# A change to a kernel

A Trainium2 kernel in Tile for eight cores. Each change is traced through the code before it is run; then its result is given, and at the end why.

## The reference

~~~python
import math
import jax, jax.numpy as jnp
from jax import lax
import numpy as np
D_MODEL = 1024
BATCH = 1
SEQ = 1024
DEPTH = 1
ATTN_WIDTH = D_MODEL // 2
ATTN_HEAD_DIM = 64
ATTN_QK_DIM = ATTN_HEAD_DIM // 2
ATTN_HEADS = ATTN_WIDTH // ATTN_HEAD_DIM
POOL_WIDTH = D_MODEL // 4
POOL_WINDOWS = (2, 4, 8, 16)
POOL_GROUPS = len(POOL_WINDOWS)
POOL_GROUP_DIM = POOL_WIDTH // POOL_GROUPS
CONV_WIDTH = D_MODEL // 4
CONV_GROUPS = 4
CONV_K = 3
MIX_WIDTH = ATTN_WIDTH + POOL_WIDTH + CONV_WIDTH
IN_WIDTH = 3 * ATTN_WIDTH + POOL_WIDTH + 3 * CONV_WIDTH
D_FF = ((8 * D_MODEL // 3 + 255) // 256) * 256
Q_BLOCK = 128
EPS = 1e-6
kernel_name = "hymba_style_diffattn_pool_shortconv_encoder"
def rmsnorm(x, g):
    xf = x.astype(jnp.float32)
    y = xf * lax.rsqrt(jnp.mean(xf * xf, axis=-1, keepdims=True) + EPS)
    return (y * g.astype(jnp.float32)).astype(x.dtype)
def alibi_slopes(n_heads):
    return jnp.asarray(np.array([2.0 ** (-8.0 * (h + 1) / n_heads) for h in range(n_heads)], dtype=np.float32))
def diff_attention(q, k, v, lam, slopes):
    b_, s_ = q.shape[0], q.shape[1]
    nblk = s_ // Q_BLOCK
    scale = ATTN_QK_DIM ** -0.5
    qb = q.reshape(b_, nblk, Q_BLOCK, ATTN_HEADS, 2, ATTN_QK_DIM).transpose(1, 0, 2, 3, 4, 5)
    kpos = jnp.arange(s_)
    def one_block(args):
        qi, blk = args
        qpos = blk * Q_BLOCK + jnp.arange(Q_BLOCK)
        dist = jnp.abs(qpos[:, None] - kpos[None, :]).astype(jnp.float32)
        bias = -slopes[:, None, None] * dist[None]
        s = jnp.einsum('bqhpd,bkhpd->bphqk', qi, k).astype(jnp.float32) * scale + bias
        p = jax.nn.softmax(s, axis=-1)
        w = p[:, 0] - lam * p[:, 1]
        return jnp.einsum('bhqk,bkhd->bqhd', w.astype(v.dtype), v)
    out = lax.map(one_block, (qb, jnp.arange(nblk)))
    return out.transpose(1, 0, 2, 3, 4).reshape(b_, s_, ATTN_HEADS, ATTN_HEAD_DIM)
def multiscale_pool(u, w_pool, pool_scale):
    b_, s_, _ = u.shape
    uf = u.astype(jnp.float32)
    csum = jnp.concatenate([jnp.zeros((b_, 1, POOL_WIDTH), jnp.float32), jnp.cumsum(uf, axis=1)], axis=1)
    t = jnp.arange(s_)
    pooled = []
    for g, w in enumerate(POOL_WINDOWS):
        cg = csum[..., g * POOL_GROUP_DIM:(g + 1) * POOL_GROUP_DIM]
        lo = jnp.clip(t - w // 2, 0, s_)
        hi = jnp.clip(t + w - w // 2, 0, s_)
        total = jnp.take(cg, hi, axis=1) - jnp.take(cg, lo, axis=1)
        cnt = (hi - lo).astype(jnp.float32)
        pooled.append(total / cnt[None, :, None])
    pooled = jnp.stack(pooled, axis=2)
    diff = pooled - uf.reshape(b_, s_, POOL_GROUPS, POOL_GROUP_DIM)
    mixed = jnp.einsum('bsgc,gcd->bsgd', diff, w_pool.astype(jnp.float32))
    return (mixed.reshape(b_, s_, POOL_WIDTH) * pool_scale.astype(jnp.float32)).astype(u.dtype)
def short_gated_conv(b_gate, c_gate, xh, conv_w):
    u = c_gate * xh
    up = jnp.pad(u, ((0, 0), (1, 1), (0, 0)))
    y = conv_w[0] * up[:, :-2] + conv_w[1] * up[:, 1:-1] + conv_w[2] * up[:, 2:]
    return b_gate * y
def modulate(h, shift, scale):
    return h * (1.0 + scale[:, None, :]) + shift[:, None, :]
def setup_float32(seed: int = 0) -> dict:
    key = jax.random.key(0)
    ks = jax.random.split(key, 20)
    f32 = jnp.float32
    n = lambda k, shape, s: jax.random.normal(k, shape, f32) * s
    return {
        "x": n(ks[0], (BATCH, SEQ, D_MODEL), 1.0),
        "c": n(ks[1], (BATCH, D_MODEL), 1.0),
        "w_ada": n(ks[2], (DEPTH, D_MODEL, 6 * D_MODEL), D_MODEL ** -0.5),
        "b_ada": n(ks[3], (DEPTH, 6 * D_MODEL), 0.02),
        "g_mix": 1.0 + n(ks[4], (DEPTH, D_MODEL), 0.1),
        "w_in": n(ks[5], (DEPTH, D_MODEL, IN_WIDTH), D_MODEL ** -0.5),
        "lambda_q1": n(ks[6], (DEPTH, ATTN_QK_DIM), 0.1),
        "lambda_k1": n(ks[7], (DEPTH, ATTN_QK_DIM), 0.1),
        "lambda_q2": n(ks[8], (DEPTH, ATTN_QK_DIM), 0.1),
        "lambda_k2": n(ks[9], (DEPTH, ATTN_QK_DIM), 0.1),
        "g_subln": 1.0 + n(ks[10], (DEPTH, ATTN_WIDTH), 0.1),
        "w_pool": n(ks[11], (DEPTH, POOL_GROUPS, POOL_GROUP_DIM, POOL_GROUP_DIM), POOL_GROUP_DIM ** -0.5),
        "pool_scale": 1.0 + n(ks[12], (DEPTH, POOL_WIDTH), 0.1),
        "conv_w": n(ks[13], (DEPTH, CONV_K, CONV_WIDTH), 0.5),
        "w_out": n(ks[14], (DEPTH, MIX_WIDTH, D_MODEL), MIX_WIDTH ** -0.5),
        "g_ffn": 1.0 + n(ks[15], (DEPTH, D_MODEL), 0.1),
        "w_gate_up": n(ks[16], (DEPTH, D_MODEL, 2 * D_FF), D_MODEL ** -0.5),
        "w_down": n(ks[17], (DEPTH, D_FF, D_MODEL), D_FF ** -0.5),
        "g_final": 1.0 + n(ks[18], (D_MODEL,), 0.1),
    }
def reference_float32(x, c, w_ada, b_ada, g_mix, w_in, lambda_q1, lambda_k1, lambda_q2, lambda_k2,
              g_subln, w_pool, pool_scale, conv_w, w_out, g_ffn, w_gate_up, w_down, g_final):
    b_, s_, _ = x.shape
    slopes = alibi_slopes(ATTN_HEADS)
    c_act = jax.nn.silu(c)
    o_q, o_k, o_v = ATTN_WIDTH, 2 * ATTN_WIDTH, 3 * ATTN_WIDTH
    o_p = o_v + POOL_WIDTH
    o_b, o_c = o_p + CONV_WIDTH, o_p + 2 * CONV_WIDTH
    for l in range(DEPTH):
        mod = c_act @ w_ada[l] + b_ada[l]
        sh1, sc1, gt1, sh2, sc2, gt2 = jnp.split(mod, 6, axis=-1)
        h = modulate(rmsnorm(x, g_mix[l]), sh1, sc1)
        proj = h @ w_in[l]
        q = proj[..., :o_q].reshape(b_, s_, ATTN_HEADS, 2, ATTN_QK_DIM)
        k = proj[..., o_q:o_k].reshape(b_, s_, ATTN_HEADS, 2, ATTN_QK_DIM)
        v = proj[..., o_k:o_v].reshape(b_, s_, ATTN_HEADS, ATTN_HEAD_DIM)
        u_pool = proj[..., o_v:o_p]
        b_gate, c_gate, x_conv = proj[..., o_p:o_b], proj[..., o_b:o_c], proj[..., o_c:]
        lambda_init = 0.8 - 0.6 * math.exp(-0.3 * l)
        lam = (jnp.exp(jnp.sum(lambda_q1[l].astype(jnp.float32) * lambda_k1[l].astype(jnp.float32)))
               - jnp.exp(jnp.sum(lambda_q2[l].astype(jnp.float32) * lambda_k2[l].astype(jnp.float32)))
               + lambda_init)
        attn = diff_attention(q, k, v, lam, slopes)
        attn = rmsnorm(attn, g_subln[l].reshape(ATTN_HEADS, ATTN_HEAD_DIM)) * (1.0 - lambda_init)
        y_a = attn.reshape(b_, s_, ATTN_WIDTH)
        y_b = multiscale_pool(u_pool, w_pool[l], pool_scale[l])
        y_c = short_gated_conv(b_gate, c_gate, x_conv, conv_w[l])
        mixed = jnp.concatenate([y_a, y_b, y_c], axis=-1) @ w_out[l]
        x = x + gt1[:, None, :] * mixed
        h = modulate(rmsnorm(x, g_ffn[l]), sh2, sc2)
        gate, up = jnp.split(h @ w_gate_up[l], 2, axis=-1)
        x = x + gt2[:, None, :] * ((jax.nn.silu(gate) * up) @ w_down[l])
    return rmsnorm(x, g_final)
_drawn_inputs = setup_float32
def setup_float32(seed=0):
    import zlib
    import numpy as np
    out = dict(_drawn_inputs(seed))
    spreads = {}
    factors = {'lambda_q1': 8.0, 'lambda_k1': 8.0, 'lambda_q2': 6.15, 'lambda_k2': 8.0}
    for name, (base, spread) in spreads.items():
        noise = np.random.default_rng([zlib.crc32(name.encode()), seed]).standard_normal(out[name].shape)
        drawn = base * np.exp(spread * noise) if base else spread * noise
        out[name] = __import__('jax').numpy.asarray(drawn.astype(out[name].dtype))
    for name, factor in factors.items():
        out[name] = (out[name] * factor).astype(out[name].dtype)
    return out
def setup_inputs():
    return {k: jnp.asarray(v).astype(jnp.bfloat16) for k, v in setup_float32(0).items()}
def reference(**inputs):
    out = reference_float32(**{k: v.astype(jnp.float32) for k, v in inputs.items()})
    return jax.tree.map(lambda v: v.astype(jnp.bfloat16), out)
~~~

## The kernel

This version passes the check below. Parts that the changes do not touch are left out, as marked.

~~~python
import contextlib
import numpy as np
import ml_dtypes
from concourse import bass, mybir
from concourse.libnrt import PhysicalAddress, logical_to_physical_core_id
from concourse.replica_groups import get_dma_mask_from_physical
BF = mybir.dt.bfloat16
F32 = mybir.dt.float32
AF = mybir.ActivationFunctionType
ALU = mybir.AluOpType
AX = mybir.AxisListType
ds = bass.ds
EPS = 1e-6
LAMBDA_INIT = 0.2
QSCALE = 32 ** -0.5
GROUPS = [list(range(8))]
A8 = ("core_a", "core_b", "hbm")
def input_shard_spec():
    return {
        "x": (None, A8, None),
        "c": (None, A8),
        "w_ada": (None, A8, None),
        "g_subln": (None, A8),
    }
def _tables():
# ... lines 26 to 32 left out
    for h in range(8):
# ... lines 34 to 43 left out
        t = h * 128 + np.arange(128)
        for g, w in enumerate((2, 4, 8, 16)):
            lo = np.clip(t - w // 2, 0, 1024)
            hi = np.clip(t + w - w // 2, 0, 1024)
            b = 64 * (g % 2)
            edge[h, b:b + 64, 2 + 128 * (g // 2):130 + 128 * (g // 2)] = 1.0 / (hi - lo)
    return dict(
        aug=aug.astype(bf), ct=ct.astype(bf),
        ident=np.eye(128).astype(bf), edge=edge.astype(np.float32),
    )
def kernel(tc, ins, outs):
    with contextlib.ExitStack() as es:
        _body(tc, ins, outs, es)
def _body(tc, ins, outs, es):
    nc = tc.nc
    T = {k: nc.inline_tensor(v, name="tab_" + k) for k, v in _tables().items()}
# ... lines 60 to 62 left out
    PE, ACT, DVE, POOL, SP = nc.tensor, nc.scalar, nc.vector, nc.gpsimd, nc.sync
    SYNC = mybir.DependencyInfo(mybir.DependencyClass.Sync, mybir.DependencyReason.DATA)
    per = es.enter_context(tc.sbuf_pool(name="per", bufs=1))
# ... lines 66 to 69 left out
    mid = es.enter_context(tc.sbuf_pool(name="mid", bufs=1, side="right"))
    wpo = es.enter_context(tc.sbuf_pool(name="wpo", bufs=1, side="right"))
    attn = contextlib.ExitStack()
    at_ = attn.enter_context(tc.sbuf_pool(name="at_", bufs=1, side="right"))
    es.enter_context(tc.manual_schedule())
    ACT.preload_act_table_set("natural_log_exp_and_others")
    wz = per.tile([128, 512], BF, name="wz")
    DVE.memset(wz[:], 0.0)
    xo = per.tile([128, 1024], BF, name="xo")
    SP.dma_start(out=xo[:], in_=x)
    crow = per.tile([1, 128], BF, name="crow")
    SP.dma_start(out=crow[:], in_=ins["c"][:, :])
    ident = per.tile([128, 128], BF, name="ident")
    SP.dma_start(out=ident[:], in_=T["ident"][:, :])
    wa = ea.tile([128, 48, 128], BF, name="wa")
    adav = w_ada.rearrange("p (m c) -> p m c", c=128)
    SP.dma_start(out=wa[:, 0:16, :], in_=adav[:, 0:16, :])
    pid = SP.partition_id()
    pid_g = POOL.partition_id()
    G = ea.tile([128, 2, 10, 512], BF, name="G")
# ... lines 90 to 93 left out
    sm = per.tile([72, 128], BF, name="sm")
# ... lines 95 to 97 left out
    wbd = mid.tile([128, 2, 128], BF, name="wbd")
    POOL.memset(wbd[:], 0.0)
    QK = at_.tile([128, 4, 1024], BF, name="QK")
    DVE.memset(QK[:].rearrange("p a b -> p (a b)").bitcast(F32), 0.0)
    wr = ea.tile([128, 8, 192], BF, name="wr")
    for s in range(3):
        SP.dma_start(out=wr[:, :, s * 64:(s + 1) * 64],
                     in_=w_in[:, ds(pid * 64 + s * 512, 64)].rearrange("(j p) c -> p j c", p=128))
    for p in range(2):
        SP.dma_start(out=QK[64 + 32 * p:69 + 32 * p, p:p + 3], in_=T["aug"][ds(pid, 1), :, p:p + 3, :].rearrange("o a b c -> (o a) b c"))
    CT = at_.tile([128, 128], BF, name="CT")
    SP.dma_start(out=CT[:], in_=T["ct"][ds(pid, 1)].rearrange("o a c -> (o a) c"))
    lv = per.tile([128, 4, 32], BF, name="lv")
    for i, nm in enumerate(("lambda_q1", "lambda_k1", "lambda_q2", "lambda_k2")):
        SP.dma_start(out=lv[:, i, :], in_=ins[nm][0].partition_broadcast(128))
    gb = per.tile([128, 64], BF, name="gb")
    SP.dma_start(out=gb[:], in_=ins["g_subln"][0].partition_broadcast(128))
    edge = mid.tile([128, 258], F32, name="edge")
    SP.dma_start(out=edge[:], in_=T["edge"][ds(pid, 1)].rearrange("o a b -> (o a) b"))
    for g in range(4):
        b = 64 * (g % 2)
        SP.dma_start(out=wbd[b:b + 64, g // 2, b:b + 64], in_=ins["w_pool"][0, g])
    bulk, issued = [], []
    wpc = wpo.tile([128, 8, 1024], BF, name="wpc", offset=0)
    wo = wpo.tile([128, 8, 1024], BF, name="wo", offset=16384)
    NT = [(i * 512, 512) for i in range(5)] + [(2560, 256)]
    NF = len(NT)
    gsrc = w_gu.rearrange("(j p) c -> p j c", p=128)
    wg, wd = {}, {}
    for h in range(2):
        bulk.append(lambda h=h: SP.dma_start(out=wpc[:, 4 * h:4 * h + 4, :], in_=w_in[512 * h:512 * h + 512, 1536:2560].rearrange("(j p) c -> p j c", p=128)))
    for h in range(2):
        bulk.append(lambda h=h: SP.dma_start(out=wa[:, 16 + 16 * h:32 + 16 * h, :], in_=adav[:, 16 + 16 * h:32 + 16 * h, :]))
    for h in range(2):
        bulk.append(lambda h=h: SP.dma_start(out=wo[:, 4 * h:4 * h + 4, :], in_=w_out[512 * h:512 * h + 512, :].rearrange("(j p) c -> p j c", p=128)))
    def q_gu(pool, i):
        def go(b, h):
            o, n = NT[i]
            if i not in wg:
                wg[i] = pool().tile([128, 2, 8, n], BF, name=f"wg{i}")
            return SP.dma_start(out=wg[i][:, b, 4 * h:4 * h + 4], in_=gsrc[:, 4 * h:4 * h + 4, 2816 * b + o:2816 * b + o + n])
        for b in range(2):
            for h in range(2):
                bulk.append(lambda b=b, h=h: go(b, h))
    def q_dn(i):
        def go(h):
            o, n = NT[i]
            nj = n // 128
            if i not in wd:
                wd[i] = (pools["late1"].tile([128, nj, 1024], BF, name=f"wd{i}") if i < 4 else
                         wpo.tile([128, nj, 1024], BF, name=f"wd{i}", offset=20480 + 8192 * (i - 4)))
            s = slice(h * nj // 2, (h + 1) * nj // 2)
            return SP.dma_start(out=wd[i][:, s], in_=w_dn[o + s.start * 128:o + s.stop * 128, :].rearrange("(j p) c -> p j c", p=128))
        for h in range(2):
            bulk.append(lambda h=h: go(h))
    pools = {}
    for i in range(NF):
        q_gu((lambda: wts) if i < 4 else (lambda: pools["late2"]) if i == 4 else (lambda: pools["late1"]), i)
        if i > 0:
            q_dn(i - 1)
    q_dn(NF - 1)
    gfb = per.tile([128, 1024], BF, name="gfb")
    bulk.append(lambda: SP.dma_start(out=gfb[:], in_=ins["g_final"][:].partition_broadcast(128)))
    def pump(n, after=None):
        for _ in range(min(n, len(bulk))):
            d = bulk.pop(0)()
            if len(issued) >= 3:
                tc.add_manual_dep(d.ins, issued[-3].ins.name, SYNC, reason="pace")
            if after is not None:
                tc.add_manual_dep(d.ins, after.ins.name, SYNC, reason="gate")
                after = None
            issued.append(d)
    eps = per.tile([128, 1], F32, name="eps")
    DVE.memset(eps[:], EPS)
    one11 = per.tile([1, 1], BF, name="one11")
    DVE.memset(one11[:], 1.0)
    vaug = at_.tile([128, 8, 2, 65], BF, name="vaug")
    DVE.memset(vaug[:, :, :, 64:65], 1.0)
    def rsqrt(dst, ss, n, tag):
        ln = wk.tile([128, dst.shape[1]], F32, name="ln", tag="ln" + tag)
        ACT.activation(out=ln[:], in_=ss, func=AF.Ln, bias=eps[:], scale=1.0 / n)
        return ACT.activation(out=dst, in_=ln[:], func=AF.Exp, scale=-0.5)
    xoT = per.tile([128, 8, 128], BF, name="xoT")
    madA = ea.tile([128, 8, 16], F32, name="madA")
    madB = per.tile([128, 8, 32], F32, name="madB")
    mpA = per.tile([128, 16], F32, name="mpA")
    mpB = per.tile([128, 32], F32, name="mpB")
    smT = per.tile([128, 72], F32, name="smT")
    modsA = per.tile([128, 16], F32, name="modsA")
    modsB = per.tile([128, 32], F32, name="modsB")
    A1 = per.tile([128, 8], F32, name="A1")
    A2 = per.tile([128, 8], F32, name="A2")
    sh1b = per.tile([128, 8], BF, name="sh1b")
    ps = es.enter_context(tc.psum_pool(name="ps", bufs=1))
    BK = 2048
    pst = ps.tile([128, 512], F32, name="pst", offset=0)
    tp = [ps.tile([128, 4, 128], BF, name=f"tp{a}", offset=(1 + a) * BK) for a in range(2)]
    smp = ps.tile([128, 72], BF, name="smp", offset=3 * BK)
    pq = [ps.tile([128, 512], F32, name=f"pq{h}", offset=(4 + h) * BK) for h in range(2)]
    pvb = ps.tile([128, 64], F32, name="pvb", offset=3 * BK)
    pv = ps.tile([128, 8, 64], F32, name="pv", offset=7 * BK)
    def warm(pt, n):
        for _ in range(n):
            PE.matmul(pt[:], lhsT=wz[:, 0:128], rhs=wz[:], start=True, stop=True)
    dmy = ps.tile([128, 512], F32, name="dmy", offset=6 * BK)
    warm(dmy, 5)
    PE.matmul(pst[:, 0:1], lhsT=crow[:], rhs=one11[:], start=True, stop=True)
    warm(dmy, 2)
    ce = per.tile([128, 1], F32, name="ce")
    cact = per.tile([128, 1], BF, name="cact")
    ss = per.tile([128, 2], F32, name="ss")
    sst = per.tile([128, 1], F32, name="sst")
    rs = per.tile([128, 1], F32, name="rs")
    junk = wk.tile([128, 1024], BF, name="junk", bufs=1)
    xs = wk.tile([128, 1024], BF, name="xs", bufs=1)
    ACT.activation(out=junk[:, 0:512], in_=xo[:, 0:512], func=AF.Square, accum_out=ss[:, 0:1])
    DVE.scalar_tensor_tensor(out=junk[:, 512:1024], in0=xo[:, 512:1024], scalar=1.0, in1=xo[:, 512:1024],
                             op0=ALU.mult, op1=ALU.mult, accum_out=ss[:, 1:2])
    DVE.tensor_tensor(out=sst[:], in0=ss[:, 0:1], in1=ss[:, 1:2], op=ALU.add)
    rsqrt(rs[:], sst[:], 1024, "x")
    ACT.activation(out=ce[:], in_=pst[:, 0:1], func=AF.Exp, scale=-1.0)
    for h in range(2):
        DVE.tensor_scalar(out=xs[:, h * 512:(h + 1) * 512], in0=xo[:, h * 512:(h + 1) * 512], scalar1=rs[:], scalar2=None, op0=ALU.mult)
    DVE.tensor_scalar(out=ce[:], in0=ce[:], scalar1=1.0, scalar2=None, op0=ALU.add)
    DVE.reciprocal(out=ce[:], in_=ce[:])
    DVE.tensor_tensor(out=cact[:], in0=pst[:, 0:1], in1=ce[:], op=ALU.mult)
    for j in range(8):
        PE.transpose(out=tp[j // 4][:, j % 4, :], in_=xs[:, j * 128:(j + 1) * 128], identity=ident[:])
    for m in range(16):
        PE.matmul(pst[:, 16 + m:17 + m], lhsT=wa[:, m, :], rhs=cact[:], start=True, stop=True)
    warm(dmy, 2)
    PE.transpose(out=smp[:], in_=sm[:], identity=ident[0:72, 0:72])
    warm(dmy, 3)
    DVE.tensor_copy(out=xoT[:, 0:4, :], in_=tp[0][:])
    ACT.copy(out=xoT[:, 4:8, :], in_=tp[1][:])
    DVE.tensor_copy(out=mpA[:], in_=pst[:, 16:32])
    ACT.copy(out=smT[:], in_=smp[:])
    with tc.collective(replica_groups=GROUPS, shared_outs=[madA[:], G[:, 0, 1:9, :], G[:, 1, 1:9, 0:256], G[:, 1, 1:9, 256:512]], sems=4) as cc:
# ... lines 236 to 244 left out
        cc.wait_inc(s3, i3, acquire=[G[:, 1, 1:9, 256:512]])
    DVE.tensor_reduce(out=modsA[:], in_=madA[:].rearrange("p r m -> p m r"), axis=AX.X, op=ALU.add)
    DVE.tensor_tensor(out=modsA[:], in0=modsA[:], in1=smT[:, 0:16], op=ALU.add)
    DVE.scalar_tensor_tensor(out=A1[:], in0=modsA[:, 8:16], scalar=1.0, in1=smT[:, 48:56], op0=ALU.add, op1=ALU.mult)
    gate = DVE.tensor_copy(out=sh1b[:], in_=modsA[:, 0:8])
    pump(7, after=gate)
    ws = ea.tile([128, 8, 192], BF, name="ws")
    for j in range(8):
        if j % 5 < 3:
            DVE.tensor_scalar(out=ws[:, j, :], in0=wr[:, j, :], scalar1=A1[:, j:j + 1], scalar2=None, op0=ALU.mult)
        else:
            ACT.activation(out=ws[:, j, :], in_=wr[:, j, :], func=AF.Copy, scale=A1[:, j:j + 1])
    for j in range(8):
        PE.matmul(pst[:, 64:65], lhsT=wr[:, j, 0:128], rhs=sh1b[:, j:j + 1], start=(j == 0), stop=(j == 7))
    for j in range(8):
        PE.matmul(pvb[:], lhsT=sh1b[:, j:j + 1].to_broadcast([128, 128]), rhs=wr[:, j, 128:192], start=(j == 0), stop=(j == 7))
    warm(dmy, 2)
    qkb = per.tile([128, 1], F32, name="qkb")
    qkbs = per.tile([128, 1], F32, name="qkbs")
    vb = per.tile([128, 64], F32, name="vb")
    DVE.tensor_copy(out=qkb[:], in_=pst[:, 64:65])
    DVE.tensor_scalar(out=qkbs[:], in0=qkb[:], scalar1=QSCALE, scalar2=None, op0=ALU.mult)
    DVE.tensor_copy(out=vb[:], in_=pvb[:])
    hown = mid.tile([128, 8, 144], BF, name="hown")
    for j in range(8):
        DVE.tensor_scalar(out=hown[:, j, 8:136], in0=xoT[:, j, :], scalar1=A1[:, j:j + 1], scalar2=modsA[:, j:j + 1],
                          op0=ALU.mult, op1=ALU.add)
    lp = per.tile([128, 2, 32], F32, name="lp")
    ls = per.tile([128, 2], F32, name="ls")
    neglam = per.tile([128, 1], F32, name="neglam")
    gbs = per.tile([128, 64], F32, name="gbs")
    lv2 = lv[:].rearrange("p (a b) f -> p a b f", b=2)
    DVE.tensor_tensor(out=lp[:], in0=lv2[:, :, 0, :], in1=lv2[:, :, 1, :], op=ALU.mult)
    DVE.tensor_reduce(out=ls[:], in_=lp[:], axis=AX.X, op=ALU.add)
    def qk(j0, j1, h):
        for j in range(j0, j1):
            last = PE.matmul(pq[h][:], lhsT=ws[:, j, 0:128], rhs=Gv[:, j // 4, 1 + 4 * h:5 + 4 * h, j % 4, :],
                             start=(j == 0), stop=(j == 7), skip_group_check=True)
        return last
# ... lines 284 to 289 left out
    halo = mid.tile([128, 8, 2, 8], BF, name="halo")
# ... lines 291 to 300 left out
    for h in (1, 0):
# ... lines 302 to 306 left out
        for p in range(2):
            R = slice(32 * p, 32 * p + 32)
# ... lines 309 to 312 left out
    DVE.scalar_tensor_tensor(out=neglam[:], in0=ls[:, 1:2], scalar=-LAMBDA_INIT, in1=ls[:, 0:1],
                             op0=ALU.add, op1=ALU.subtract)
    DVE.scalar_tensor_tensor(out=vb[:], in0=vb[:], scalar=neglam[:], in1=vb[:], op0=ALU.mult, op1=ALU.add)
    DVE.tensor_scalar(out=gbs[:], in0=gb[:], scalar1=1.0 - LAMBDA_INIT, scalar2=None, op0=ALU.mult)
    def vproj(i0, i1):
        for i in range(i0, i1):
            for j in range(8):
                PE.matmul(pv[:, i, :], lhsT=Gv[:, j // 4, 1 + i, j % 4, :], rhs=ws[:, j, 128:192],
                          start=(j == 0), stop=(j == 7))
    asend = per.tile([128, 8, 64], BF, name="asend")
    arecv = per.tile([128, 8, 64], BF, name="arecv")
    mixT = per.tile([128, 8, 128], BF, name="mixT")
    gt1b = per.tile([128, 1024], BF, name="gt1b")
    gt2b = per.tile([128, 1024], BF, name="gt2b")
    AT = at_.tile([128, 8, 64], F32, name="AT")
    asq = per.tile([128, 8], F32, name="asq")
    ars = per.tile([128, 8], F32, name="ars")
    mT = per.tile([32, 128], BF, name="mT")
    up = mid.tile([128, 2, 144], F32, name="up")
    cv = mid.tile([128, 2, 3, 144], F32, name="cv")
    yc = mid.tile([128, 2, 128], F32, name="yc")
    Stiles = {}
    red = {}
    PT = {}
    def S(t, p, h):
        qt = 7 - t
        if (t, p, h) not in Stiles:
            Stiles[t, p, h] = ps.tile([128, 512], F32, name="S", offset=0, bufs=4)
        s = Stiles[t, p, h]
        qs = slice(qt * 128, (qt + 1) * 128)
        a, b = h * 512, (h + 1) * 512
        d0, d1 = qt * 128, (qt + 1) * 128
        if a < d0:
            e = min(b, d0)
            PE.matmul(s[:, 0:e - a], lhsT=QK[:, 3 * p, qs], rhs=QK[:, 1, a:e], start=True, stop=True)
        if b > d1:
            z = max(a, d1)
            PE.matmul(s[:, z - a:512], lhsT=QK[:, 3 * p, qs], rhs=QK[:, 2, z:b], start=True, stop=True)
        if a <= d0 < b:
            PE.matmul(s[:, d0 - a:d1 - a], lhsT=QK[:, 3 * p, qs], rhs=QK[:, 1, d0:d1], start=True, stop=False)
            PE.matmul(s[:, d0 - a:d1 - a], lhsT=CT[:], rhs=ident[:], start=False, stop=True)
    def mx(t, p, h):
        if t not in red:
            red[t] = wk.tile([128, 2, 2], F32, name="red")
        DVE.tensor_reduce(out=red[t][:, p, h:h + 1], in_=Stiles.pop((t, p, h))[:], axis=AX.X, op=ALU.max)
    nms = {}
    def nmax(t, p0=0, p1=2):
        if t not in nms:
            nms[t] = wk.tile([128, 2], BF, name="nm")
        DVE.tensor_reduce(out=nms[t][:, p0:p1], in_=red[t][:, p0:p1, :], axis=AX.X, op=ALU.max, negate=True)
    OB = {}
    def ob():
        if not OB:
            OB[0] = ps.tile([128, 512], F32, name="OB", offset=6 * BK)
        return OB[0]
    def mr(t, maps=(0, 1)):
        for p in maps:
            r = 64 + 32 * p
            PE.matmul(ob()[r:r + 1, 384:512], lhsT=nms[t][:, p:p + 1], rhs=ident[:], start=True, stop=True)
    def mrc(t, maps=(0, 1)):
        qt = 7 - t
        for p in maps:
            r = 64 + 32 * p
            ACT.copy(out=QK[r:r + 1, 3 * p, qt * 128:(qt + 1) * 128], in_=ob()[r:r + 1, 384:512])
    ST = {}
    def st(t, g, maps=(0, 1)):
        qt = 7 - t
        qs = slice(qt * 128, (qt + 1) * 128)
        for p in maps:
            ST[t, g, p] = ps.tile([128, 4, 128], F32, name="ST", offset=4 * BK, bufs=2)
            for ki in range(4):
                kt = 4 * g + ki
                ks = slice(kt * 128, (kt + 1) * 128)
                PE.matmul(ST[t, g, p][:, ki, :], lhsT=QK[:, 2 if kt > qt else 1, ks], rhs=QK[:, 3 * p, qs],
                          start=True, stop=(kt != qt))
                if kt == qt:
                    PE.matmul(ST[t, g, p][:, ki, :], lhsT=ident[:], rhs=CT[:], start=False, stop=True)
    def ex(t, g, maps=(0, 1)):
        if t not in PT:
            PT[t] = at_.tile([128, 2, 8, 128], BF, name="PT", bufs=2)
        for p in maps:
            ACT.activation(out=PT[t][:, p, 4 * g:4 * g + 4, :], in_=ST.pop((t, g, p))[:], func=AF.Exp)
    def pvm(t):
        o = 192 * (t % 2)
        for p in range(2):
            for kt in range(8):
                PE.matmul(ob()[:, o + 65 * p:o + 65 * p + 65], lhsT=PT[t][:, p, kt, :], rhs=vaug[:, kt, p, :],
                          start=(kt == 0), stop=(kt == 7))
        PT.pop(t)
    OS = {}
    def oc(t):
        o = 192 * (t % 2)
        OS[t] = wk.tile([128, 2, 65], F32, name="OS", bufs=3)
        ACT.copy(out=OS[t][:].rearrange("q p c -> q (p c)"), in_=ob()[:, o:o + 130])
    def comb(t):
        O = OS.pop(t)[:] if t < 7 else OS.pop(t)
        rc = wk.tile([128, 2], F32, name="rc")
        DVE.reciprocal(out=rc[:], in_=O[:, :, 64])
        yield
        tt = wk.tile([128, 64], F32, name="tt")
        DVE.scalar_tensor_tensor(out=tt[:], in0=O[:, 0, 0:64], scalar=rc[:, 0:1], in1=vb[:], op0=ALU.mult, op1=ALU.add)
        yield
        DVE.scalar_tensor_tensor(out=AT[:, t, :], in0=O[:, 1, 0:64], scalar=rc[:, 1:2], in1=tt[:], op0=ALU.mult, op1=ALU.add)
        yield
        jk = wk.tile([128, 64], F32, name="jk")
        DVE.scalar_tensor_tensor(out=jk[:], in0=AT[:, t, :], scalar=1.0, in1=AT[:, t, :], op0=ALU.mult, op1=ALU.mult,
                                 accum_out=asq[:, t:t + 1])
        yield
    SQ = at_.tile([128, 6, 64], F32, name="SQ")
    def comb_pool(t):
        O = OS.pop(t)
        rc = wk.tile([128, 2], F32, name="rc")
        DVE.reciprocal(out=rc[:], in_=O[:, :, 64])
        POOL.tensor_scalar(out=AT[:, t, :], in0=O[:, 0, 0:64], scalar1=rc[:, 0:1], scalar2=None, op0=ALU.mult)
        v = wk.tile([128, 64], F32, name="cmb")
        POOL.tensor_scalar(out=v[:], in0=O[:, 1, 0:64], scalar1=rc[:, 1:2], scalar2=None, op0=ALU.mult)
        POOL.tensor_tensor(out=v[:], in0=v[:], in1=vb[:], op=ALU.add)
        POOL.tensor_tensor(out=AT[:, t, :], in0=AT[:, t, :], in1=v[:], op=ALU.add)
        POOL.tensor_tensor(out=SQ[:, t, :], in0=AT[:, t, :], in1=AT[:, t, :], op=ALU.mult)
    def squares(t0, t1):
        DVE.tensor_reduce(out=asq[:, t0:t1], in_=SQ[:, t0:t1, :], axis=AX.X, op=ALU.add)
    def subln(t0, t1):
        rsqrt(ars[:, t0:t1], asq[:, t0:t1], 64, "a")
        for t in range(t0, t1):
            DVE.scalar_tensor_tensor(out=asend[:, 7 - t, :], in0=AT[:, t, :], scalar=ars[:, t:t + 1],
                                     in1=gbs[:], op0=ALU.mult, op1=ALU.mult)
    def misc(dt=F32, n=512):
        return ps.tile([128, n], dt, name="misc", offset=7 * BK)
    def f_ada():
        pt = misc()
        for m in range(32):
            PE.matmul(pt[:, m:m + 1], lhsT=wa[:, 16 + m, :], rhs=cact[:], start=True, stop=True)
        yield
        ACT.copy(out=mpB[:], in_=pt[:, 0:32])
        with tc.collective(replica_groups=GROUPS, shared_outs=[madB[:]], sems=1) as cc:
            inc = cc.remote_dma_broadcast_einops(madB[:], mpB[:], remote_sem=cc.sems[0], repeat="R p f -> S p R f")
            cc.wait_inc(cc.sems[0], inc, acquire=[madB[:]])
    def f_mods():
        DVE.tensor_reduce(out=modsB[:], in_=madB[:].rearrange("p r m -> p m r"), axis=AX.X, op=ALU.add)
        DVE.tensor_tensor(out=modsB[:], in0=modsB[:], in1=smT[:, 16:48], op=ALU.add)
        DVE.scalar_tensor_tensor(out=A2[:], in0=modsB[:, 16:24], scalar=1.0, in1=smT[:, 56:64], op0=ALU.add, op1=ALU.mult)
        mb = wk.tile([128, 32], BF, name="mb")
        DVE.tensor_copy(out=mb[:], in_=modsB[:])
        pt = misc(BF, 128)
        PE.transpose(out=pt[0:32, :], in_=mb[:], identity=ident[:])
        yield
        ACT.copy(out=mT[:], in_=pt[0:32, :])
    def f_row(m0, dst, h):
        pt = misc()
        for jj in range(4):
            m = m0 + 4 * h + jj
            PE.matmul(pt[:, jj * 128:(jj + 1) * 128], lhsT=ident[0:32, m:m + 1].to_broadcast([32, 128]), rhs=mT[:],
                      start=True, stop=True)
        yield
        ACT.copy(out=dst[:, h * 512:(h + 1) * 512], in_=pt[:])
    def f_pc(m, dst, then=None):
        pt = misc()
        for j in range(8):
            PE.matmul(pt[:, 0:144], lhsT=wpc[:, j, m * 128:(m + 1) * 128], rhs=hown[:, j, :], start=(j == 0), stop=(j == 7))
        yield
        ACT.copy(out=dst, in_=pt[:, 0:144])
        if then:
            then()
    s2t = mid.tile([128, 2, 143], F32, name="s2t")
    s4t = mid.tile([128, 2, 141], F32, name="s4t")
    s8t = mid.tile([128, 137], F32, name="s8t")
    s16t = mid.tile([128, 129], F32, name="s16t")
    dT = mid.tile([128, 2, 128], BF, name="dT")
    def f_pool():
        POOL.tensor_tensor(out=s2t[:], in0=up[:, :, 0:143], in1=up[:, :, 1:144], op=ALU.add)
        POOL.tensor_tensor(out=s4t[:], in0=s2t[:, :, 0:141], in1=s2t[:, :, 2:143], op=ALU.add)
        POOL.tensor_tensor(out=s8t[:], in0=s4t[:, 1, 0:137], in1=s4t[:, 1, 4:141], op=ALU.add)
        POOL.tensor_tensor(out=s16t[:], in0=s8t[:, 0:129], in1=s8t[:, 8:137], op=ALU.add)
        tot = [s2t[0:64, 0, 7:135], s4t[64:128, 0, 6:134], s8t[0:64, 4:132], s16t[64:128, 0:128]]
        for g in range(4):
            P = slice(64 * (g % 2), 64 * (g % 2) + 64)
            m_ = wk.tile([128, 128], F32, name="m_")
            c0 = 2 + 128 * (g // 2)
            POOL.tensor_tensor(out=m_[P, :], in0=tot[g], in1=edge[P, c0:c0 + 128], op=ALU.mult)
            POOL.tensor_tensor(out=dT[P, g // 2, :], in0=m_[P, :], in1=up[P, g // 2, 8:136], op=ALU.subtract)
    def conv():
        u = wk.tile([128, 2, 144], F32, name="u", bufs=1)
        DVE.tensor_tensor(out=u[:], in0=cv[:, :, 1, :], in1=cv[:, :, 0, :], op=ALU.mult)
        for t in range(2):
            DVE.tensor_scalar(out=yc[:, t, :], in0=u[:, t, 7:135], scalar1=smT[:, 64 + t:65 + t], scalar2=None, op0=ALU.mult)
        for k in (1, 2):
            for t in range(2):
                DVE.scalar_tensor_tensor(out=yc[:, t, :], in0=u[:, t, 7 + k:135 + k], scalar=smT[:, 64 + 2 * k + t:65 + 2 * k + t],
                                         in1=yc[:, t, :], op0=ALU.mult, op1=ALU.add)
        DVE.tensor_tensor(out=mixT[:, 6:8, :], in0=yc[:], in1=cv[:, :, 2, 8:136], op=ALU.mult)
    def f_wbd():
        pt = misc()
        for t in range(2):
            PE.matmul(pt[:, t * 128:(t + 1) * 128], lhsT=wbd[:, t, :], rhs=dT[:, t, :], start=True, stop=True)
        yield
        for t in range(2):
            ACT.activation(out=mixT[:, 4 + t, :], in_=pt[:, t * 128:(t + 1) * 128], func=AF.Copy, scale=smT[:, 70 + t:71 + t])
    pcv = {}
    def pcm(t, n):
        if t not in pcv:
            pcv[t] = ps.tile([128, 3, 144], F32, name=f"pcv{t}", offset=(3 + 2 * t) * BK)
        m = (6, 4, 2)[n] + t
        for j in range(8):
            PE.matmul(pcv[t][:, n, :], lhsT=wpc[:, j, m * 128:(m + 1) * 128], rhs=hown[:, j, :], start=(j == 0), stop=(j == 7))
    fillB = {1: f_ada(), 3: f_mods(), 4: f_row(0, gt1b, 0), 5: f_row(0, gt1b, 1)}
    fillA = {0: f_pc(0, up[:, 0, :]), 1: f_pc(1, up[:, 1, :], f_pool)}
    blocks = ((0, 1), (1, 1), (0, 0), (1, 0))
    vproj(0, 3)
    S(0, 0, 1)
    S(0, 0, 0)
    vproj(3, 5)
    S(0, 1, 1)
    S(0, 1, 0)
    vproj(5, 8)
    ACT.copy(out=vaug[:, :, 0, 0:64], in_=pv[:])
    ACT.activation(out=vaug[:, :, 1, 0:64], in_=pv[:], func=AF.Copy, scale=neglam[:])
    for p in range(2):
        mx(0, p, 1)
# ... lines 531 to 543 left out
    ex(0, 0, (1,))
    def scale_out(j, eng=DVE):
        eng.tensor_tensor(out=wo[:, j, :], in0=wo[:, j, :], in1=gt1b[:], op=ALU.mult)
    none = iter(())
    fa = none
    for t in range(8):
# ... lines 550 to 571 left out
        if 1 < t < 7:
            comb_pool(t - 2)
        for k in {6: (4, 5)}.get(t, ()):
            scale_out(k)
        ex(t, 1)
        if t == 6:
            for k in (2, 3, 1):
                scale_out(k, POOL)
        fb = fillB.get(t, none)
        next(fb, None)
        if t < 6:
            S(t + 2, *blocks[2])
            S(t + 2, *blocks[3])
        for _ in fb:
            pass
        if t == 1:
            early.close()
            pools["late1"] = es.enter_context(tc.sbuf_pool(name="late1", bufs=1, reuse_waits="tile"))
            pump(13)
        if t == 6:
            squares(0, 4)
            subln(0, 4)
            pcm(0, 0)
        fa = fillA.get(t, none)
        next(fa, None)
    PARTS = ((0, 512), (512, 256), (768, 256))
    py = [ps.tile([128, w], F32, name=f"py{h}", offset=h * BK) for h, (c, w) in enumerate(PARTS)]
    def out_proj(lhs, rhs, h, start=False, stop=False):
        c, w = PARTS[h]
        PE.matmul(py[h][:], lhsT=lhs, rhs=rhs[:, c:c + w], start=start, stop=stop, skip_group_check=True)
    pcm(0, 1)
    for _ in comb(6):
        pass
    squares(4, 5)
    scale_out(0)
    rsqrt(ars[:, 4:7], asq[:, 4:7], 64, "a")
    pvm(7)
    for h in range(3):
        out_proj(ident[:], xo, h, start=True)
    OS[7] = OB[0][:, 192:322].rearrange("q (p c) -> q p c", p=2)
    for _ in comb(7):
        pass
    rsqrt(ars[:, 7:8], asq[:, 7:8], 64, "a")
    for t in range(4, 8):
        sent = DVE.scalar_tensor_tensor(out=asend[:, 7 - t, :], in0=AT[:, t, :], scalar=ars[:, t:t + 1], in1=gbs[:],
# ... lines 617 to 624 left out
    with tc.collective(replica_groups=GROUPS, shared_outs=[arecv[:]], sems=1) as cc:
        inc = cc.remote_dma_broadcast_einops(arecv[:], asend[:], remote_sem=cc.sems[0], rearrange="R p S f -> S p R f")
        cc.wait_inc(cc.sems[0], inc, acquire=[arecv[:]])
    h2T = xoT
    pa = ps.tile([128, 4, 128], BF, name="pa", offset=4 * BK)
    dm = ps.tile([128, 512], F32, name="dmy2", offset=4 * BK)
    prow = [ps.tile([128, 512], F32, name=f"prow{h}", offset=(5 + h) * BK) for h in range(2)]
    av = arecv[:].rearrange("p r f -> p (r f)")
    pump(100, after=sent)
    for t in range(2):
        ACT.copy(out=cv[:, t], in_=pcv[t][:])
    conv()
    scale_out(6)
    scale_out(7)
    s1v = per.tile([128, 3], F32, name="s1v")
    for j in (4, 5):
        for h in range(3):
            out_proj(mixT[:, j, :], wo[:, j, :], h)
    for j in range(4):
        PE.transpose(out=pa[:, j, :], in_=av[:, j * 128:(j + 1) * 128], identity=ident[:])
    for j in (0, 2):
        ACT.copy(out=mixT[:, j:j + 2, :], in_=pa[:, j:j + 2, :])
    for h in range(3):
        for j in (0, 1, 2, 3, 6, 7):
            out_proj(mixT[:, j, :], wo[:, j, :], h, stop=(j == 7))
        jk2 = wk.tile([128, 1024], BF, name="junk", bufs=1)
        w = PARTS[h][1]
        ACT.activation(out=jk2[:, 0:w], in_=py[h][:], func=AF.Square, accum_out=s1v[:, h:h + 1])
    for h in range(2):
        for jj in range(4):
            m = 24 + 4 * h + jj
            PE.matmul(prow[h][:, jj * 128:(jj + 1) * 128], lhsT=ident[0:32, m:m + 1].to_broadcast([32, 128]), rhs=mT[:],
                      start=True, stop=True)
    x1h = wpo.tile([128, 1024], BF, name="x1h", offset=0)
    x1l = wpo.tile([128, 1024], BF, name="x1l", offset=2048)
    for h in range(2):
        c, w = PARTS[h]
        DVE.tensor_copy(out=x1h[:, c:c + w], in_=py[h][:])
    s1t = per.tile([128, 1], F32, name="s1t")
    r1 = per.tile([128, 1], F32, name="r1")
    dr = per.tile([128, 128], BF, name="dr")
    DVE.tensor_reduce(out=s1t[:], in_=s1v[:], axis=AX.X, op=ALU.add)
    DVE.tensor_copy(out=x1h[:, 768:1024], in_=py[2][:])
    rsqrt(r1[:], s1t[:], 1024, "1")
    DVE.tensor_scalar(out=dr[:], in0=ident[:], scalar1=r1[:], scalar2=None, op0=ALU.mult)
    warm(dm, 4)
    pa2 = [ps.tile([128, 4, 128], F32, name=f"pa2{b}", offset=(3 + 4 * b) * BK) for b in range(2)]
    for j in range(8):
        PE.matmul(pa2[j % 2][:, j // 2, :], lhsT=x1h[:, j * 128:(j + 1) * 128], rhs=dr[:], start=True, stop=True)
    warm(dm, 2)
    for j in range(8):
        b, k = j % 2, j // 2
        if b == 0:
            DVE.tensor_scalar(out=h2T[:, j, :], in0=pa2[b][:, k, :], scalar1=A2[:, j:j + 1], scalar2=modsB[:, 8 + j:9 + j],
                              op0=ALU.mult, op1=ALU.add)
        else:
            ACT.activation(out=h2T[:, j, :], in_=pa2[b][:, k, :], func=AF.Identity, scale=A2[:, j:j + 1],
                           bias=modsB[:, 8 + j:9 + j])
    for h, (c, w) in enumerate(PARTS):
        DVE.tensor_tensor(out=x1l[:, c:c + w], in0=py[h][:], in1=x1h[:, c:c + w], op=ALU.subtract)
    for h in range(2):
        DVE.tensor_copy(out=gt2b[:, h * 512:(h + 1) * 512], in_=prow[h][:])
    ACT.preload_act_table_set("silu_and_others")
    pgu = [[ps.tile([128, 4, 128], F32, name=f"pgu{b}{i}", offset=(4 + 2 * i + b) * BK) for b in range(2)] for i in range(2)]
    pd = [ps.tile([128, w], F32, name=f"pd{h}", offset=h * BK) for h, (c, w) in enumerate(PARTS)]
    aT = {}
    def gateup(i):
        o, n = NT[i]
        nj = n // 128
        t = pgu[i % 2]
        for b in range(2):
            for f in range(nj):
                for j in range(8):
                    PE.matmul(t[b][:, f, :], lhsT=wg[i][:, b, j, f * 128:(f + 1) * 128], rhs=h2T[:, j, :],
                              start=(j == 0), stop=(j == 7))
        sg = wk.tile([128, 4, 128], F32, name="sg")
        ACT.activation(out=sg[:, 0:nj], in_=t[0][:, 0:nj], func=AF.Silu)
        aT[i] = wk.tile([128, 4, 128], BF, name="aT", bufs=3)
        for k in {2: (0,), 3: (1, 2), 4: (3,), 5: (4, 5)}.get(i, ()):
            scale_dn(k)
        DVE.tensor_tensor(out=aT[i][:, 0:nj], in0=t[1][:, 0:nj], in1=sg[:, 0:nj], op=ALU.mult)
    def scale_dn(i):
        nj = NT[i][1] // 128
        for a in range(0, nj, 2):
            DVE.tensor_tensor(out=wd[i][:, a:a + 2], in0=wd[i][:, a:a + 2],
                              in1=gt2b[:].unsqueeze(1).to_broadcast([128, 2, 1024]), op=ALU.mult)
    def down(i, h):
        c, w = PARTS[h]
        nj = NT[i][1] // 128
        for j in range(nj):
            PE.matmul(pd[h][:], lhsT=aT[i][:, j, :], rhs=wd[i][:, j, c:c + w],
                      start=False, stop=(i == NF - 1 and j == nj - 1), skip_group_check=True)
    for i in range(NF):
        gateup(i)
        if i == 1:
            for h, (c, w) in enumerate(PARTS):
                for n, part in enumerate((x1h, x1l)):
                    PE.matmul(pd[h][:], lhsT=ident[:], rhs=part[:, c:c + w], start=(n == 0), stop=False,
                              skip_group_check=True)
        if i >= 2:
            for h in range(3):
                down(i - 2, h)
    ACT.preload_act_table_set("natural_log_exp_and_others")
    ev = [wpo.tile([128, 7, 256], BF, name=f"ev{q}", offset=4096 * q) for q in range(4)]
    evs = wpo.tile([128, 4, 256], BF, name="evs", offset=16384)
    xg = [gt1b[:].bitcast(F32), mixT[:].rearrange("p a b -> p (a b)").bitcast(F32)]
    s2v = per.tile([128, 3], F32, name="s2v")
    for h, (c, w) in enumerate(PARTS):
        down(NF - 2, h)
        down(NF - 1, h)
        jk2 = wk.tile([128, 1024], BF, name="junk", bufs=1)
        ACT.activation(out=jk2[:, 0:w], in_=pd[h][:], func=AF.Square, accum_out=s2v[:, h:h + 1])
        if h < 2:
            DVE.tensor_tensor(out=xg[h][:, 0:w], in0=pd[h][:], in1=gfb[:, c:c + w], op=ALU.mult)
    s2s = per.tile([128, 1], F32, name="s2s")
    r2 = per.tile([128, 1], F32, name="r2")
    DVE.tensor_reduce(out=s2s[:], in_=s2v[:], axis=AX.X, op=ALU.add)
    rsqrt(r2[:], s2s[:], 1024, "1")
    c, w = PARTS[2]
    DVE.tensor_tensor(out=xg[1][:, 256:512], in0=pd[2][:], in1=gfb[:, c:c + w], op=ALU.mult)
    for q in range(4):
        part = xg[q // 2][:, (q % 2) * 256:(q % 2) * 256 + 256]
        if q % 2 == 0:
            DVE.tensor_scalar(out=evs[:, q, :], in0=part, scalar1=r2[:], scalar2=None, op0=ALU.mult)
        else:
            ACT.activation(out=evs[:, q, :], in_=part, func=AF.Copy, scale=r2[:])
    with tc.collective(replica_groups=GROUPS, shared_outs=[e[:] for e in ev], sems=4) as cc:
        for arm in tc.SwitchCoreId([mybir.EngineType.Pool], n=128):
# ... lines 753 to 756 left out
            if r == 0:
                cc.wait_entry_barrier(synchronizes=[e[:] for e in ev])
                for q in range(4):
                    cc.wait_inc(cc.sems[q], sum(bin(m).count("1") for m in masks[1:]), acquire=[ev[q][:]])
            else:
                for q in range(4):
                    cc.remote_dma(ev[q][:, r - 1, :], evs[:, q, :], remote_sem=cc.sems[q], pid=root.pnc,
                                  routing_id=root.rid, dma_engine_mask=masks[r])
    for q in (0, 2):
        SP.dma_start(out=out[0:128, q * 256:q * 256 + 512].rearrange("p (q f) -> p q f", q=2), in_=evs[:, q:q + 2, :], cond=(pid == 0))
    for q in range(4):
        SP.dma_start(out=out[128:1024, q * 256:(q + 1) * 256].rearrange("(r p) f -> p r f", p=128), in_=ev[q][:], cond=(pid == 0))
~~~

## The check

Each version is built for the chip and then run in the instruction-level simulator with its race detector on. The run must end, and the outputs must be finite and agree with the reference within bounds. A version can fail by a data race, a semaphore race, a deadlock, NaN or inf, wrong values, a read of memory that it has not written, or a refusal by the build. The simulator fills memory that was never written with NaN and refuses most reads of bytes that still belong to an earlier tile. Tile gives a tile its slot at its first write; tiles of one tag take their slots in the order in which the code first writes them, while other ready work may be reordered; a deadlock over slots is found when the kernel is built.

## Change 1, to the kernel above

~~~diff
--- before.py
+++ after.py
@@ -125,9 +125,9 @@
     gsrc = w_gu.rearrange("(j p) c -> p j c", p=128)
     wg, wd = {}, {}
     for h in range(2):
+        bulk.append(lambda h=h: SP.dma_start(out=wa[:, 16 + 16 * h:32 + 16 * h, :], in_=adav[:, 16 + 16 * h:32 + 16 * h, :]))
+    for h in range(2):
         bulk.append(lambda h=h: SP.dma_start(out=wpc[:, 4 * h:4 * h + 4, :], in_=w_in[512 * h:512 * h + 512, 1536:2560].rearrange("(j p) c -> p j c", p=128)))
-    for h in range(2):
-        bulk.append(lambda h=h: SP.dma_start(out=wa[:, 16 + 16 * h:32 + 16 * h, :], in_=adav[:, 16 + 16 * h:32 + 16 * h, :]))
     for h in range(2):
         bulk.append(lambda h=h: SP.dma_start(out=wo[:, 4 * h:4 * h + 4, :], in_=w_out[512 * h:512 * h + 512, :].rearrange("(j p) c -> p j c", p=128)))
     def q_gu(pool, i):
@@ -173,9 +173,9 @@
     DVE.memset(one11[:], 1.0)
     vaug = at_.tile([128, 8, 2, 65], BF, name="vaug")
     DVE.memset(vaug[:, :, :, 64:65], 1.0)
-    def rsqrt(dst, ss, n, tag):
+    def rsqrt(dst, ss, n, tag, bias=eps):
         ln = wk.tile([128, dst.shape[1]], F32, name="ln", tag="ln" + tag)
-        ACT.activation(out=ln[:], in_=ss, func=AF.Ln, bias=eps[:], scale=1.0 / n)
+        ACT.activation(out=ln[:], in_=ss, func=AF.Ln, bias=bias[:], scale=1.0 / n)
         return ACT.activation(out=dst, in_=ln[:], func=AF.Exp, scale=-0.5)
     xoT = per.tile([128, 8, 128], BF, name="xoT")
     madA = ea.tile([128, 8, 16], F32, name="madA")
@@ -514,8 +514,8 @@
         m = (6, 4, 2)[n] + t
         for j in range(8):
             PE.matmul(pcv[t][:, n, :], lhsT=wpc[:, j, m * 128:(m + 1) * 128], rhs=hown[:, j, :], start=(j == 0), stop=(j == 7))
-    fillB = {1: f_ada(), 3: f_mods(), 4: f_row(0, gt1b, 0), 5: f_row(0, gt1b, 1)}
-    fillA = {0: f_pc(0, up[:, 0, :]), 1: f_pc(1, up[:, 1, :], f_pool)}
+    fillB = {0: f_ada(), 3: f_mods(), 4: f_row(0, gt1b, 0), 5: f_row(0, gt1b, 1)}
+    fillA = {1: f_pc(0, up[:, 0, :]), 2: f_pc(1, up[:, 1, :], f_pool)}
     blocks = ((0, 1), (1, 1), (0, 0), (1, 0))
     vproj(0, 3)
     S(0, 0, 1)
@@ -575,7 +575,7 @@
             scale_out(k)
         ex(t, 1)
         if t == 6:
-            for k in (2, 3, 1):
+            for k in (2, 3):
                 scale_out(k, POOL)
         fb = fillB.get(t, none)
         next(fb, None)
@@ -603,7 +603,6 @@
     for _ in comb(6):
         pass
     squares(4, 5)
-    scale_out(0)
     rsqrt(ars[:, 4:7], asq[:, 4:7], 64, "a")
     pvm(7)
     for h in range(3):
@@ -633,9 +632,9 @@
     pump(100, after=sent)
     for t in range(2):
         ACT.copy(out=cv[:, t], in_=pcv[t][:])
+    for k in (0, 1, 6, 7):
+        scale_out(k)
     conv()
-    scale_out(6)
-    scale_out(7)
     s1v = per.tile([128, 3], F32, name="s1v")
     for j in (4, 5):
         for h in range(3):
@@ -645,7 +644,10 @@
     for j in (0, 2):
         ACT.copy(out=mixT[:, j:j + 2, :], in_=pa[:, j:j + 2, :])
     for h in range(3):
-        for j in (0, 1, 2, 3, 6, 7):
+        for j in range(4):
+            out_proj(mixT[:, j, :], wo[:, j, :], h)
+    for h in range(3):
+        for j in (6, 7):
             out_proj(mixT[:, j, :], wo[:, j, :], h, stop=(j == 7))
         jk2 = wk.tile([128, 1024], BF, name="junk", bufs=1)
         w = PARTS[h][1]
@@ -656,18 +658,19 @@
             PE.matmul(prow[h][:, jj * 128:(jj + 1) * 128], lhsT=ident[0:32, m:m + 1].to_broadcast([32, 128]), rhs=mT[:],
                       start=True, stop=True)
     x1h = wpo.tile([128, 1024], BF, name="x1h", offset=0)
-    x1l = wpo.tile([128, 1024], BF, name="x1l", offset=2048)
-    for h in range(2):
-        c, w = PARTS[h]
-        DVE.tensor_copy(out=x1h[:, c:c + w], in_=py[h][:])
-    s1t = per.tile([128, 1], F32, name="s1t")
+    pre = per.tile([128, 2], F32, name="pre")
     r1 = per.tile([128, 1], F32, name="r1")
     dr = per.tile([128, 128], BF, name="dr")
-    DVE.tensor_reduce(out=s1t[:], in_=s1v[:], axis=AX.X, op=ALU.add)
+    def fold(sv):
+        DVE.tensor_tensor(out=pre[:, 0:1], in0=sv[:, 0:1], in1=sv[:, 1:2], op=ALU.add)
+        DVE.tensor_scalar(out=pre[:, 1:2], in0=pre[:, 0:1], scalar1=1.0 / 1024, scalar2=EPS, op0=ALU.mult, op1=ALU.add)
+    DVE.tensor_copy(out=x1h[:, 0:512], in_=py[0][:])
+    fold(s1v)
+    DVE.tensor_copy(out=x1h[:, 512:768], in_=py[1][:])
     DVE.tensor_copy(out=x1h[:, 768:1024], in_=py[2][:])
-    rsqrt(r1[:], s1t[:], 1024, "1")
-    DVE.tensor_scalar(out=dr[:], in0=ident[:], scalar1=r1[:], scalar2=None, op0=ALU.mult)
-    warm(dm, 4)
+    rsqrt(r1[:], s1v[:, 2:3], 1024, "1", bias=pre[:, 1:2])
+    ACT.activation(out=dr[:], in_=ident[:], func=AF.Copy, scale=r1[:])
+    warm(dm, 3)
     pa2 = [ps.tile([128, 4, 128], F32, name=f"pa2{b}", offset=(3 + 4 * b) * BK) for b in range(2)]
     for j in range(8):
         PE.matmul(pa2[j % 2][:, j // 2, :], lhsT=x1h[:, j * 128:(j + 1) * 128], rhs=dr[:], start=True, stop=True)
@@ -680,23 +683,21 @@
         else:
             ACT.activation(out=h2T[:, j, :], in_=pa2[b][:, k, :], func=AF.Identity, scale=A2[:, j:j + 1],
                            bias=modsB[:, 8 + j:9 + j])
-    for h, (c, w) in enumerate(PARTS):
-        DVE.tensor_tensor(out=x1l[:, c:c + w], in0=py[h][:], in1=x1h[:, c:c + w], op=ALU.subtract)
     for h in range(2):
         DVE.tensor_copy(out=gt2b[:, h * 512:(h + 1) * 512], in_=prow[h][:])
     ACT.preload_act_table_set("silu_and_others")
     pgu = [[ps.tile([128, 4, 128], F32, name=f"pgu{b}{i}", offset=(4 + 2 * i + b) * BK) for b in range(2)] for i in range(2)]
-    pd = [ps.tile([128, w], F32, name=f"pd{h}", offset=h * BK) for h, (c, w) in enumerate(PARTS)]
+    pd = py
     aT = {}
     def gateup(i):
         o, n = NT[i]
         nj = n // 128
         t = pgu[i % 2]
         for b in range(2):
-            for f in range(nj):
-                for j in range(8):
-                    PE.matmul(t[b][:, f, :], lhsT=wg[i][:, b, j, f * 128:(f + 1) * 128], rhs=h2T[:, j, :],
-                              start=(j == 0), stop=(j == 7))
+            fj = [(f, j) for j in range(8) for f in range(nj)] if i == 0 and b == 0 else [(f, j) for f in range(nj) for j in range(8)]
+            for f, j in fj:
+                PE.matmul(t[b][:, f, :], lhsT=wg[i][:, b, j, f * 128:(f + 1) * 128], rhs=h2T[:, j, :],
+                          start=(j == 0), stop=(j == 7), skip_group_check=True)
         sg = wk.tile([128, 4, 128], F32, name="sg")
         ACT.activation(out=sg[:, 0:nj], in_=t[0][:, 0:nj], func=AF.Silu)
         aT[i] = wk.tile([128, 4, 128], BF, name="aT", bufs=3)
@@ -716,11 +717,6 @@
                       start=False, stop=(i == NF - 1 and j == nj - 1), skip_group_check=True)
     for i in range(NF):
         gateup(i)
-        if i == 1:
-            for h, (c, w) in enumerate(PARTS):
-                for n, part in enumerate((x1h, x1l)):
-                    PE.matmul(pd[h][:], lhsT=ident[:], rhs=part[:, c:c + w], start=(n == 0), stop=False,
-                              skip_group_check=True)
         if i >= 2:
             for h in range(3):
                 down(i - 2, h)
@@ -736,10 +732,9 @@
         ACT.activation(out=jk2[:, 0:w], in_=pd[h][:], func=AF.Square, accum_out=s2v[:, h:h + 1])
         if h < 2:
             DVE.tensor_tensor(out=xg[h][:, 0:w], in0=pd[h][:], in1=gfb[:, c:c + w], op=ALU.mult)
-    s2s = per.tile([128, 1], F32, name="s2s")
     r2 = per.tile([128, 1], F32, name="r2")
-    DVE.tensor_reduce(out=s2s[:], in_=s2v[:], axis=AX.X, op=ALU.add)
-    rsqrt(r2[:], s2s[:], 1024, "1")
+    fold(s2v)
+    rsqrt(r2[:], s2v[:, 2:3], 1024, "1", bias=pre[:, 1:2])
     c, w = PARTS[2]
     DVE.tensor_tensor(out=xg[1][:, 256:512], in0=pd[2][:], in1=gfb[:, c:c + w], op=ALU.mult)
     for q in range(4):
~~~

### Trace

1. The hunks, in order.
   a. `bulk`: the two `wa` loads now precede the two `wpc` loads.
   b. `rsqrt` gains `bias=eps`.
   c. `fillB` runs `f_ada` at t=0 instead of 1; `fillA` runs the two `f_pc` at 1 and 2 instead of 0 and 1 (`misc`, bank 7).
   d. `scale_out(1)` leaves POOL at t=6, `scale_out(0)` leaves its place after `squares(4, 5)`; rows 0, 1, 6, 7 of `wo` are scaled on DVE before `conv()`.
   e. The last `out_proj` loop is split: j 0..3 for all h, then 6 and 7 per h (`py`, banks 0 to 2).
   f. `x1l`, `s1t` and `s2s` go; `pre` and `fold` come; `dr` moves to ACT; `warm(dm, 4)` becomes 3.
   g. `pd = py`; the identity matmuls that reloaded x1h and x1l go.
   h. `gateup` for i=0, b=0 runs j outside f, with `skip_group_check=True` (`pgu00`, bank 4).
   i. The final norm uses `fold(s2v)`.

2. Hunk a. `pump(7, after=gate)` takes seven entries: formerly wpc, wpc, wa, wa, wo, wo, wg0; now wa, wa, wpc, wpc, wo, wo, wg0. The same set is issued before the loop, the gate still falls on the first, and pacing still links each to the third before it. `wa` is read by `f_ada` and `wpc` by `f_pc`, both after that pump. Closed.

3. Hunk c. Is bank 7 free at t=0? `f_ada` takes `misc()` after `ACT.copy(out=vaug[:, :, 0, 0:64], in_=pv[:])` and the scaled copy have been written, so the bank-7 successor follows the last readers of `pv`. `f_ada` reads `wa` columns 16 to 47 and `cact`, both produced earlier. Its generator is emptied by `for _ in fb: pass` in the same trip.
   `early.close()` at t=1 now comes a trip after the reads of `wa`, so that is looser than before. `f_pc(0)` starts at the end of t=1 and `f_pc(1)` at the end of t=2. The line finishing a pending `fa` is left out; formerly a pending `fa` crossed into t=1, which also had a `fillB` entry, and now one crosses into t=3, which has one too. The printed pattern is the same with a shifted t. `madB` is reduced at t=3, after `wait_inc` acquires it. `up` is complete before `f_pool`, called as `then` of the second `f_pc`. No fault is visible here.

4. Hunk d. Is each row of `wo` scaled exactly once? Rows 4, 5 at t=6 on DVE; 2, 3 on POOL; 0, 1, 6, 7 in the new loop. That is all eight, once each in the printed lines. `gt1b` is finished by `f_row` at t=4 and 5. Rows 0, 1, 6, 7 are first read by the later `out_proj` loops. `tensor_tensor` on SBUF bf16 is legal on both engines. Closed.

5. Hunk e. For h=0 the sequence on bank 0 is the identity with start, then j=4, 5, then 0..3, then 6, 7 with stop. Only one `start=True` falls on each of banks 0, 1, 2, and each bank holds only one group. The sum over eight j is complete before Square reads `py[h]`. Closed.

6. Hunks f and i. `fold(s1v)` gives pre0 = s0+s1 and pre1 = pre0/1024 + EPS. The Ln then takes s2/1024 + pre1, which is the mean of squares plus eps. `pre[:, 1:2]` is a [128,1] fp32 operand, legal as a bias; a second `[:]` on it is a plain index. The columns of `s1v` are written by the three Squares and read later through tracked tiles. `fold(s2v)` rewrites `pre` after the first Ln has read it, also tracked. ACT Copy with `scale=r1[:]` on bf16 SBUF is a form the kernel uses elsewhere. `x1h` is written over 0:512, 512:768, 768:1024 before the `pa2` matmuls. Closed.

7. Hunk g. Does `down` add onto x1 in `py`? Between the last `out_proj` and `down(0, h)`, who touches banks 0 to 2? `dm` is bank 4, `pa2` banks 3 and 7, `prow` 5 and 6, `pgu` 4 to 7. None is 0, 1 or 2, so the written bits of `py` stay set. The Trainium skill's PSUM page says that `last_mm` has no effect and that a matmul without `first_mm` adds where the bit is set. `down` uses `start=False`, so it adds to fp32 x1. The removed identity matmuls only rebuilt that value. Closed.

8. Hunk h. `pgu00` is [128, 4, 128] fp32: 512 × 4 = 2048 bytes, exactly bank 4. For i=0, n=512 and nj=4, so `fj` is (0,0), (1,0), (2,0), (3,0), (0,1), (1,1), and so on to (3,7). The flag is `start=(j == 0)`, so the first four matmuls all carry start, into columns 0, 128, 256, 384 of one bank, with all 128 partitions written. Does each start spare the other column blocks?
   The Trainium skill's PSUM page says that `first_mm` clears the bits, not the data, of the whole 2 KiB bank across the quadrants written, and that two groups open there cannot both use it.

9. By hand. (0,0): bits cleared, block 0 written and set. (1,0): bank cleared, block 0 included; block 1 set. (2,0): only block 2 set. (3,0): only block 3 set. Then (0,1), start False: block 0's bit is clear, so it overwrites and the j=0 product is lost. (1,1) and (2,1) do the same for blocks 1 and 2. (3,1) finds its bit set and adds. Middle trip j=4: all four bits are set, so all add. Last trip j=7: all add, then stop.
   Result: blocks 0, 1, 2 hold the sum over j=1..7, block 3 over j=0..7. `skip_group_check=True` only silences a check, and no line restores the j=0 terms.

10. Is the same true of b=1 or i>0? There the order is f outside j, so each group finishes before the next start; a clear then costs nothing, because finished blocks receive no more matmuls. The fault is confined to `t[0]` of i=0.

11. How large is the effect? 384 of 2816 gate columns lack 128 of 1024 contraction terms, about a third of the gate's standard deviation in those columns. `AF.Silu` reads them, `aT[0]` carries them into `down(0, h)`, and the error spreads to every output column. With roughly 0.35 × sqrt(384/2816) ≈ 0.13 of the FFN term, scaled by gt2, the final output shifts by some hundredths against rms near one. The values stay finite, since every column has been written.

12. Forecast. Every place but one closes; the `pd = py` reuse is sound by step 7. The interleaved starts in bank 4 lose the j=0 term of three blocks on every schedule, with no race, hang or NaN. Failure by wrong values is expected; the remaining doubt is whether the bound is loose enough to hide it.

Verdict before the run: it gives wrong values (chance of passing: 8 in 100).

### Result

The version gave wrong values.

~~~text
AssertionError: relative error 6.079837e-02 > 2e-2
assert 0.06079836691079605 < 0.02
~~~

## Trying a fix

Steps 8 and 9 found it: relative error 6.079837e-02 against 2e-2 is three blocks of `pgu00` without their j=0 products. A repair can clear the bank once, before its first matmul, and keep j outside f; separate banks per block are not free.

~~~diff
--- before.py
+++ after.py
@@ -698,5 +698,5 @@
             for f, j in fj:
                 PE.matmul(t[b][:, f, :], lhsT=wg[i][:, b, j, f * 128:(f + 1) * 128], rhs=h2T[:, j, :],
-                          start=(j == 0), stop=(j == 7), skip_group_check=True)
+                          start=(j == 0 and (f == 0 or i + b > 0)), stop=(j == 7), skip_group_check=True)
         sg = wk.tile([128, 4, 128], F32, name="sg")
         ACT.activation(out=sg[:, 0:nj], in_=t[0][:, 0:nj], func=AF.Silu)
~~~

For i=0, b=0 only (0, 0) carries start. It clears all of bank 4, so (1, 0), (2, 0) and (3, 0) overwrite on clear bits and every later j adds. Both gate halves elsewhere keep their flags. The new risk is that a matmul with start=False into bytes this tile has not yet written is taken for a read of unwritten memory; a smaller one is a second numeric fault under 6e-2. Chance of passing: 88 in 100.

The patched version passed the check.

The pass confirms that a single start for bank 4 in the j-outer loop of `i=0`, `b=0` removes the wrong values, and that a `start=False` matmul onto cleared bits of a block not yet written is accepted; the patched version was not run on a chip. The patch cures the fault, adds no order and gives up no part of the change. `skip_group_check=True` still covers the f-outer `gateup` loops too, which do not need it.

## Why change 1 failed

The deciding rule is from the Trainium skill's PSUM page: a matmul with `first_mm` clears the written bits, not the data, of the whole 2 KiB bank over the quadrants written. Before the change, f ran outside j, so each block's group had finished before the next start cleared its bits. A chip would be harmed too: the page records this overwrite as measured on trn2, with no error raised.

The trace in hindsight. The forecast was right. Steps 8 and 9 decided it, and their count of the lost terms holds. Step 10 confines the loss rightly to `t[0]` of i=0. Step 11's "some hundredths" is an estimate, consistent with the reported 0.0608. Step 3 rested partly on the left-out line that finishes a pending `fa`. The patched version leaves `pd = py` and `fold` in place, so its pass supports steps 6 and 7 in the simulator.

To carry over. When a loop swap interleaves accumulation groups that share a PSUM bank and quadrants, follow the written bits through each `start=True`: a later group's start makes an earlier group's next matmul overwrite its partial sum.
